# Two-layer conditioned transformer with s5, mla, gdn and nsa mixers

A Trainium2 kernel in Tile, and a series of changes to it. Each change is traced through the code, then its result is given.

The kernel runs a two-layer transformer over 256 tokens of width 2048, with four mixer branches and a feed-forward part per layer. Most intermediates live in one large SBUF tile, `self.ar`, cut into column ranges by offsets such as `A_TAB`, `A_ROT` and `A_OT`, while weights stream through pools such as `raw`, `rawa`, `rawm` and `accp`. Matmuls write PSUM tiles from `mmt` and from two pools that `mx` picks by `self.lane`, and ScalarE and VectorE copy the results out. Python generators interleave the modulation, table and gemm work in program order. Dependencies are tracked through the tiles and ranges that each instruction reads and writes, and `after` adds issue-order edges where the schedule needs them.

## The inputs

The reference program's inputs, by name, type and shape:

~~~text
x: float32 [1, 256, 2048]
c: float32 [1, 2048]
positions: int32 [1, 256]
w_ada: float32 [2, 2048, 12288]
b_ada: float32 [2, 12288]
norm_pre_mix: float32 [2, 2048]
norm_post_mix: float32 [2, 2048]
norm_pre_ffn: float32 [2, 2048]
norm_post_ffn: float32 [2, 2048]
w_in: float32 [2, 2048, 4564]
w_out: float32 [2, 2048, 2048]
gn_mla: float32 [2, 512]
gn_s5: float32 [2, 512]
gn_nsa: float32 [2, 512]
mla_q_norm: float32 [2, 384]
mla_w_uq: float32 [2, 384, 768]
mla_kv_norm: float32 [2, 256]
mla_w_ukv: float32 [2, 256, 1024]
s5_a_re: float32 [2, 32, 64]
s5_a_im: float32 [2, 32, 64]
s5_b_re: float32 [2, 32, 64, 16]
s5_b_im: float32 [2, 32, 64, 16]
s5_c_re: float32 [2, 32, 16, 64]
s5_c_im: float32 [2, 32, 16, 64]
s5_d: float32 [2, 512]
s5_log_step: float32 [2, 32]
s5_w_glu: float32 [2, 512, 512]
s5_b_glu: float32 [2, 512]
nsa_pos_k: float32 [2, 32, 128]
nsa_w1_k: float32 [2, 4096, 128]
nsa_w2_k: float32 [2, 128, 128]
nsa_pos_v: float32 [2, 32, 128]
nsa_w1_v: float32 [2, 4096, 128]
nsa_w2_v: float32 [2, 128, 128]
gdn_conv_w: float32 [2, 4, 1536]
gdn_a_log: float32 [2, 4]
gdn_dt_bias: float32 [2, 4]
gdn_o_norm: float32 [2, 128]
ffn_w_in: float32 [2, 2048, 11264]
ffn_conv_w: float32 [2, 3, 5632]
ffn_w_out: float32 [2, 5632, 2048]
~~~

## The kernel

This version passes the check below. Parts that the changes do not touch are left out, as marked.

~~~python
import itertools
import math
from contextlib import ExitStack
import numpy as np
import concourse.bacc as _bacc
import concourse.bass as bass
import concourse.tile as tile
from concourse import mybir
from concourse.bass_utils import run_bass_kernel_spmd
F32 = mybir.dt.float32
F32R = mybir.dt.float32r
BF = mybir.dt.bfloat16
I32 = mybir.dt.int32
AF = mybir.ActivationFunctionType
ALU = mybir.AluOpType
AX = mybir.AxisListType
PSUM = bass.MemoryType.PSUM
P = 128
D = 2048
S = 256
KT = D // P
DEPTH = 2
DFF = 5632
NF = DFF // P
EPS = 1e-6
THETA = 500000.0
NEG = -1e30
O_CQ, O_CKV, O_KPE, O_U, O_NQ, O_KC = 0, 384, 640, 704, 1216, 1728
O_NG, O_GQ, O_GK, O_GV, O_GZ, O_GA = 2496, 2508, 3020, 3532, 4044, 4556
IN_COLS = 4564
# ... lines 31 to 33 left out
MAGIC_ROUND = 12582912.0
PI_SAFE = 3.1415925
RSC = -8192.0
MBOOST = 300
BOOST = 2500
A_KVT = 0
A_SIL0 = A_KVT + 1704
A_GA = A_SIL0 + 1536
A_SIL1 = A_GA + 6160
A_GB = A_SIL1 + 1536
A_OT = A_GB + 7168
A_KEEP = A_OT + 4096
NA = A_KEEP + 1024
A_X = A_KVT
A_Z = A_X + 4096
A_GP = A_SIL1
FIRST = (O_U, O_U + 256, O_GQ, O_GK, O_GV)
PAIRS = FIRST + tuple(c + 256 for c in FIRST[2:]) + (O_GZ, O_GZ + 256, O_CQ, O_CQ + 256)
TOKEN_MAJOR = (((O_KC, 426),), ((O_KC + 426, 354), (O_GA, 8), (O_KPE, 64)), ((O_NQ, 512),))
MLA_Q = (((0, 1), 0, P), ((2, 3), 0, P), ((0, 1, 2, 3), P, 64))
A_TAB = A_SIL1
A_ROT = A_TAB + 4608
A_SCR, N_SCR = A_OT + 2048, 3072
A_GPF = A_SCR
AT = [A_ROT + g * 1024 for g in range(4)] + [A_Z + g * 1024 for g in range(5)] + [A_OT, A_OT + 1024]
OT = dict(s5=0, mla=1, gdn=2, nsa=3)
# ... lines 60 to 65 left out
NVEC = _o
KV_KC, KV_VC, KV_KS, KV_VS, KV_KW, KV_VW, KV_NG, KV_GAB, KV_KPE, KV_N = 0, 128, 256, 384, 512, 640, 768, 780, 788, 852
class Blocks:
    def __init__(self):
        self.at, self.n = {}, 0
    def add(self, k0, kn, *segs):
        w = kn * sum(n for _, n in segs)
        self.at[k0, kn, segs] = (self.n, w)
        self.n += P * w
    def lay(self, W):
        out = np.empty((W.shape[0], self.n), W.dtype)
        V = W.reshape(W.shape[0], -1, P, W.shape[2])
# ... lines 78 to 81 left out
def blocks():
    B = {nm: Blocks() for nm in ("w_in", "w_out", "ffn_w_in", "ffn_w_out", "w_ada", "mla_w_uq", "mla_w_ukv")}
# ... lines 84 to 111 left out
def layout(a):
    L = DEPTH
# ... lines 114 to 145 left out
class Region:
    def __init__(self, ar, at, size):
        self.ar, self.at, self.end = ar, at, at + size
    def __call__(self, *shape):
# ... lines 150 to 158 left out
class Ker:
    def __init__(self, ctx, tc, I, out):
        self.tc, self.nc, self.I, self.out = tc, tc.nc, I, out
        pool = lambda name, bufs, **kw: ctx.enter_context(tc.tile_pool(name=name, bufs=bufs, **kw))
        self.const = pool("const", 1)
        self.ar = self.const.tile([P, NA], F32, name="arena")
        self.x = self.ar[:, A_X:A_X + 4096].rearrange("p (t d) -> p t d", t=2)
        ht = self.const.tile([P, 8, 1024], F32, name="ht")
# ... lines 167 to 185 left out
        self.bg_credit = 0.0
    def reg(self, at, size):
        return Region(self.ar, at, size)
    def mm(self, out, lhsT, rhs, start, stop):
        self.nc.tensor.matmul(out, lhsT=lhsT, rhs=rhs, start=start, stop=stop)
    def tp(self, out, in_):
        k = in_.shape[0]
        self.nc.tensor.transpose(out, in_, self.ident[:k, :k])
    def mx(self, n=512):
        i = self.lane
        if i is None:
            i = self.turn = 1 - self.turn
        t = self.mxp[i].tile([P, 512], F32, name="mx%d" % i, tag="mx%d" % i)
        return t[:, :n]
    def mmt(self):
        return self.mmp.tile([P, 512], F32, name="mm", tag="mm")
    def sm(self, n, name="sm", dt=F32):
        return self.small.tile([P, n], dt, name=name, tag=f"{name}{n}")
    def rsqrt(self, v, y, a):
        nc = self.nc
        nc.vector.tensor_scalar(y.bitcast(I32), v.bitcast(I32), 1, None, op0=ALU.logical_shift_right)
        nc.vector.tensor_scalar(y.bitcast(I32), y.bitcast(I32), -1, 1597463007, op0=ALU.mult, op1=ALU.add)
        nc.vector.tensor_scalar(v, v, -0.5, None, op0=ALU.mult)
        for _ in range(3):
            nc.vector.tensor_tensor(a, y, y, op=ALU.mult)
            nc.vector.tensor_tensor(a, a, v, op=ALU.mult)
            nc.vector.scalar_tensor_tensor(y, a, 1.5, y, op0=ALU.add, op1=ALU.mult)
# ... lines 213 to 244 left out
    def constants(self):
        nc, c = self.nc, self.const
        I = self.I
        t = lambda shape, dt, name: c.tile(shape, dt, name=name)
# ... lines 249 to 291 left out
    def rope_tables(self):
        nc, c, I = self.nc, self.const, self.I
        self.rcos = c.tile([P, 2, 48], F32, name="rcos")
        self.rsin = c.tile([P, 2, 48], F32, name="rsin")
        r = self.reg(A_Z + 1024, 512)
        pi = r(2).bitcast(I32)
        nc.scalar.dma_start(pi, I["positions"])
        pf = r(2)
        nc.vector.tensor_copy(pf, pi)
        fr = r(48)
        nc.scalar.dma_start(fr, I["inv_freq"])
        ang = r(2, 48)
        for tt in range(2):
            nc.vector.tensor_scalar(ang[:, tt], fr, pf[:, tt:tt + 1], None, op0=ALU.mult)
        tmp = r(2, 48)
        self.sincos(ang, self.rsin, self.rcos, tmp)
    def condition(self):
        nc = self.nc
        self.condc = self.const.tile([P, KT], F32, name="condc")
        self.condz = self.reg(A_OT, 512)(KT, 32)
        cr, th = (self.small.tile([P, KT], F32, name=nm, tag=nm, bufs=1) for nm in ("ccr", "cth"))
# ... lines 313 to 318 left out
    def vectors(self):
        nc = self.nc
        self.vec = self.const.tile([P, DEPTH, NVEC], F32, name="vec")
# ... lines 322 to 325 left out
    def vs(self, l, nm):
        o, n = VEC[nm]
        return self.vec[:, l, o:o + n]
    def vcol(self, l, nm, j):
        o = VEC[nm][0] + j
        return self.vec[:, l, o:o + 1]
    def fconv(self, l, i, f):
        return self.vcol(l, "fconv", i * NF + f)
    def blk(self, nm, l, k0, kn, *segs):
        o, w = BLOCKS[nm].at[k0, kn, segs]
        src = self.I[nm]
        return bass.AP(tensor=src.tensor, offset=src.offset + l * BLOCKS[nm].n + o, ap=[[w, P], [1, w]])
    def wload(self, src):
        t = self.raw.tile([P, 1024], F32, name="raw", tag="raw")[:, :src.shape[-1]]
        with self.tc.high_priority(self.boost):
            self.last_load = self.nc.sync.dma_start(t, src)
        self.tick(self.bg_rate)
        with self.after(self.last_load):
            next(self.side, None)
        return t
    def tick(self, n):
        self.bg_credit += n
        while self.bg_credit >= 1.0:
            self.bg_credit -= 1.0
            with self.after(*([self.last_load] if self.paced else []), *self.turn_ins[:1]):
                next(self.bg, None)
    def split(self, src, hi, lo):
        self.nc.scalar.copy(hi.bitcast(F32R), src)
        self.nc.vector.tensor_sub(lo.bitcast(F32R), src, hi)
        return hi.bitcast(F32R), lo.bitcast(F32R)
    def wtile(self, src):
        return self.wsplit(self.wload(src))
    def after(self, *ins):
        ctx = ExitStack()
        for i in ins:
            ctx.enter_context(self.tc.issue_after(i.ins))
        return ctx
    def wsplit(self, t):
        h, lo = (p.tile([P, 1024], F32, name=nm, tag=nm)[:, :t.shape[-1]] for p, nm in ((self.whp, "wh"), (self.wlp, "wl")))
        self.turn_tiles += 1
        with self.tc.high_priority(self.boost), self.after(*(self.turn_ins if self.turn_tiles in (2, 3) else ())):
            return self.split(t, h, lo)
    def mm3(self, out, a, b, start, stop):
        self.mm(out, a[0], b[0], start, False)
        self.mm(out, a[0], b[1], False, False)
        self.mm(out, a[1], b[0], False, stop)
    def mload(self, src):
        t = self.rawm.tile([P, 1024], F32, name="rawm", tag="rawm")[:, :src.shape[-1]]
        with self.tc.high_priority(MBOOST):
            self.nc.sync.dma_start(t, src)
        return t
    def ada_mac(self, acc, w, kc):
        if kc == 0:
            self.nc.vector.tensor_scalar(acc, w, self.condc[:, kc:kc + 1], None, op0=ALU.mult)
        else:
            self.nc.vector.scalar_tensor_tensor(acc, w, self.condc[:, kc:kc + 1], acc, op0=ALU.mult, op1=ALU.add)
    def acct(self):
        return self.accp.tile([P, 1024], F32, name="acc", tag="acc")
    def ada(self, l, b):
        acc = self.acct()
        for kc in range(KT):
            if kc:
                yield
            w = self.rawa.tile([P, 1024], F32, name="rawa", tag="rawa")
            self.nc.sync.dma_start(w, self.blk("w_ada", l, kc, 1, (b * 1024, 1024)))
            self.ada_mac(acc, w, kc)
        cols = self.mx()
        tr = self.acct()
        nc = self.nc
        nc.vector.transpose(tr, acc)
        part = acc[:, 0:32]
        nc.vector.tensor_reduce(part, tr.rearrange("p (b j) -> p b j", j=32), axis=AX.X, op=ALU.add)
        pv = part.rearrange("p (c q) -> p c q", q=4)
# ... lines 399 to 402 left out
    def ada_quarter(self, q):
        nc = self.nc
        bank = self.mx()
        for kc in range(KT):
            pool, nm = ((self.rawa, "rawa"), (self.rawm, "rawm"), (self.accp, "acc"))[kc % 3]
            w = pool.tile([P, 1024], F32, name=nm, tag=nm)
            nc.sync.dma_start(w, self.blk("w_ada", 0, kc, 1, (q * 512, 512), (D + q * 512, 512)))
            for i in range(2):
                o = 64 * (kc % 2) + 32 * i
                self.mm(bank[o:o + 32], self.condz[:, kc], w[:, i * 512:(i + 1) * 512], kc < 2, kc >= KT - 2)
            if kc % 2 and kc < KT - 1:
                yield
        with self.first():
            r = self.small.tile([P, 512], F32, name="hf", tag="hf")
            nc.scalar.copy(r[:, 0:256], bank[:, 0:256])
            nc.vector.tensor_copy(r[:, 256:512], bank[:, 256:512])
            cols = self.mx(8)
            for c in range(4):
                self.mm(cols[:, 2 * c:2 * c + 2], r[:, c * P:(c + 1) * P], self.ident2[:, 0:64:32], True, True)
            cols = cols.rearrange("p (c i) -> p i c", i=2)
            for i in range(2):
                self.ada_out(0, 2 * i + q // 2, cols[:, i], 4 * (q % 2))
# ... lines 425 to 435 left out
    def ada_blocks(self, l, blocks):
        for b in blocks:
            yield from self.ada(l, b)
            if b % 6 == 5:
                self.gate_out(l, b // 6)
            yield
    def gate_out(self, l, which):
# ... lines 443 to 445 left out
        t = self.small.tile([P, 256], F32, name="gth", tag="gth")[:16, :P]
        nc.scalar.mul(t, ps, 1.0 / RSC)
        nc.sync.dma_start(self.gate[2 * l + which].rearrange("(j p) -> j p", p=P), t)
    def gate_rows(self, l, which):
        gp = self.reg((A_GP, A_GPF)[which], 2048)(2048)
        src = self.gate[2 * l + which]
        self.nc.sync.dma_start(gp, bass.AP(tensor=src.tensor, offset=src.offset, ap=[[0, P], [1, D]]))
        return gp
    def first(self):
        return self.tc.high_priority(BOOST + 1500)
    def row_rs(self, ss, n, eps=EPS):
        v = self.sm(ss.shape[-1], "rv")
        self.nc.vector.tensor_scalar(v, ss, 1.0 / n, eps, op0=ALU.mult, op1=ALU.add)
        y = self.sm(ss.shape[-1], "ry")
        self.rsqrt(v, y, self.sm(ss.shape[-1], "ra"))
        return y
    def set_diag(self, ss):
        r = self.rsqrt_cols(ss)
        for tt in range(2):
            i = self.nc.vector.tensor_scalar(self.diag[:, tt], self.ident, r[:, tt:tt + 1], 1.0 / RSC,
                                             op0=ALU.mult, op1=ALU.mult)
        return i
    def pre_norm(self, l, which):
        nc = self.nc
        for k2 in range(KT // 2):
# ... lines 471 to 478 left out
            h = self.small.tile([P, 512], F32, name="hf", tag="hf")
            o = k2 % 2 * 512
            hi, lo = (self.ht[4 * i + k2 // 2][:, o:o + 512] for i in range(2))
            for i in range(2):
# ... lines 483 to 485 left out
                sl = slice(i * 256, (i + 1) * 256)
                self.norm_ins = (nc.scalar.activation(h[:, sl], ps[:, sl], AF.Identity, bias=sh, scale=sc),)
            for sl in (slice(0, 256), slice(256, 512)) if k2 == 0 else (slice(0, 512),):
                (nc.scalar.copy if k2 else nc.vector.tensor_copy)(hi[:, sl].bitcast(F32R), h[:, sl])
                i = nc.vector.tensor_sub(lo[:, sl].bitcast(F32R), h[:, sl], hi[:, sl])
            if k2 == 0 and self.add_rest is not None:
                self.turn_ins = (i,) + self.turn_ins[1:]
                self.add_rest(i)
                self.add_rest = None
    def row_scale(self):
        nc = self.nc
        xT = self.ar[:, A_X:A_X + 4096]
        for i in range(4):
            nc.sync.dma_start(xT[:, i * 1024:(i + 1) * 1024], self.I["xT"][:, i * 1024:(i + 1) * 1024])
        r = self.reg(AT[7], 2048)
        sq, (v, y, a) = (r(512), r(512)), (r(256) for _ in range(3))
        ss = self.mx(256)
        for i in range(8):
            nc.scalar.activation(sq[i % 2], xT[:, i * 512:(i + 1) * 512], AF.Square)
            for j in range(2):
                self.mm(ss, self.ones, sq[i % 2][:, j * 256:(j + 1) * 256], i + j == 0, i + j == 8)
        nc.vector.tensor_scalar(v, ss, 1.0 / D, EPS, op0=ALU.mult, op1=ALU.add)
        self.rsqrt(v, y, a)
        for i in range(4):
            t = xT[:, i * 1024:(i + 1) * 1024].rearrange("p (k t) -> p k t", k=4)
            nc.vector.tensor_tensor(t, t, y[:, None, :].to_broadcast([P, 4, 256]), op=ALU.mult)
        self.xr = xT
    def norm_quarter(self, q):
        nc = self.nc
        for k2 in (2 * q, 2 * q + 1):
            h = self.small.tile([P, 512], F32, name="hf", tag="hf")
            o = k2 % 2 * 512
            hi, lo = (self.ht[4 * i + k2 // 2][:, o:o + 512] for i in range(2))
            for i in range(2):
                k = 2 * k2 + i
                sh, sc = (self.mod[:, 0, 2 * j + k // 8, k % 8:k % 8 + 1] for j in range(2))
                nc.vector.tensor_scalar(h[:, i * 256:(i + 1) * 256], self.xr[:, k * 256:(k + 1) * 256], sc, sh,
                                        op0=ALU.mult, op1=ALU.add)
            self.split(h, hi, lo)
    def norm_start(self, h):
        with self.first():
            for _ in range(2):
                next(h)
    def x_squares(self, tt, j):
        self.sq_accum(self.x[:, tt, j * 512:(j + 1) * 512], self.xx[:, tt * 4 + j:tt * 4 + j + 1])
    def x_stats(self):
        ss = self.sm(2, "ss")
        self.nc.vector.tensor_reduce(ss, self.xx.rearrange("p (t j) -> p t j", t=2), axis=AX.X, op=ALU.add)
        return ss
    def sq_accum(self, src, acc):
        junk = self.small.tile([P, 512], BF, name="junk", tag="junk", bufs=1)
        return self.nc.scalar.activation(junk[:, :src.shape[-1]], src, AF.Square, accum_out=acc)
    def post_block(self, ps, j, gp, sums, z, last, tts=(0, 1)):
        nc = self.nc
        for tt in tts:
            nc.vector.tensor_tensor(z[tt], ps[tt], gp[:, j * 512:(j + 1) * 512], op=ALU.mult)
            acc = lambda i: sums[:, i, tt, j:j + 1]
            self.sq_accum(ps[tt], acc(0))
            if not last:
                junk = self.small.tile([P, 512], F32, name="hf", tag="hf")
                nc.vector.scalar_tensor_tensor(junk, z[tt], 2.0, self.x[:, tt, j * 512:(j + 1) * 512],
                                               op0=ALU.mult, op1=ALU.mult, accum_out=acc(2))
                i = self.sq_accum(z[tt], acc(1))
        return None if last else i
    def block_sums(self):
        return self.small.tile([P, 3, 2, 4], F32, name="bs", tag="bs", bufs=1)
    def residual(self, sums, zs, done):
        nc = self.nc
        tot = self.small.tile([P, 3, 2], F32, name="bt", tag="bt", bufs=1)
# ... lines 555 to 566 left out
        def add(js, i):
            with self.after(i):
                for j in js:
                    for tt in range(2):
                        xs = self.x[:, tt, j * 512:(j + 1) * 512]
                        nc.vector.scalar_tensor_tensor(xs, zs[j][tt], r[:, tt:tt + 1], xs, op0=ALU.mult, op1=ALU.add)
        add(range(2), d)
        self.add_rest = lambda i: add(range(2, 4), i)
    def new_squares(self):
        with self.after(*self.norm_ins):
            for tt in range(2):
                for j in range(4):
                    self.x_squares(tt, j)
    def hk(self, k):
        return [self.ht[4 * i + k // 4][:, (k % 4) * 256:(k % 4 + 1) * 256].bitcast(F32R) for i in range(2)]
    def gemm_b(self, l, c0, nm=2):
        return self.finish(self.gemms_b(l, [(c0, self.mmt())], nm, KT))[0]
    @staticmethod
    def finish(gen):
        while True:
            try:
                next(gen)
            except StopIteration as e:
                return e.value
    def gemms_b(self, l, cols, nm, kc, tiles=False):
        kn = 1024 // (nm * P)
        parts = [[b[:, m * 256:(m + 1) * 256] for m in range(nm)] for _, b in cols]
# ... lines 594 to 608 left out
    def gemm_a(self, l, segs):
        N = sum(n for _, n in segs)
# ... lines 611 to 619 left out
    def spread(self, r, out):
        for i in range(r.shape[-1]):
            self.mm(out[:, i * P:(i + 1) * P], r[:, i:i + 1].to_broadcast([P, P]), self.ident, True, True)
    def norm_T(self, scr, chunks, banks, n, gains, outs):
        nc = self.nc
        ss = self.mx(2)
        i, m = 0, 2 * len(chunks)
        for bi, (b, w) in enumerate(banks):
            sq = scr[:, bi % 2 * 512:bi % 2 * 512 + w]
            nc.scalar.activation(sq, b, AF.Square)
            for j in range(w // P):
                self.mm(ss[:, j % 2:j % 2 + 1], sq[:, j * P:(j + 1) * P], self.ones[:, 0:1], i == 0, i == m - 1)
                i += 1
        R = self.mx(256)
        self.spread(self.row_rs(ss, n), R)
        for c, g, o in zip(chunks, gains, outs):
            nc.vector.scalar_tensor_tensor(o, c, g, R, op0=ALU.mult, op1=ALU.mult)
    def attn_probs(self, scr, parts, scale, gate, PT):
        nc = self.nc
        n = 0
        for tt in range(2):
            nk = (tt + 1) * P
            hb = 4 if tt == 0 else 2
            for h0 in range(0, 4, hb):
                self.tick(self.rates[2])
                ps = self.mx().rearrange("p (h k) -> p h k", h=hb)
                for j in range(hb):
                    for i, (q, k) in enumerate(parts):
                        self.mm(ps[:, j], q(h0 + j, tt), k(h0 + j)[:, :nk], i == 0, False)
                    self.mm(ps[:, j, tt * P:], self.identb, self.cmask, False, True)
                nb = self.sm(hb, "amx")
                nc.vector.tensor_reduce(nb, ps, axis=AX.X, op=ALU.max)
                nc.vector.tensor_scalar(nb, nb, -scale, None, op0=ALU.mult)
                e = scr[:, n % 2 * 512:n % 2 * 512 + 512]
                n += 1
                ev = e.rearrange("p (h k) -> p h k", h=hb)
                sums = self.sm(hb, "asm")
                for j in range(hb):
                    nc.scalar.activation(ev[:, j], ps[:, j], AF.Exp, bias=nb[:, j:j + 1], scale=scale,
                                         accum_out=sums[:, j:j + 1])
                nc.vector.reciprocal(sums, sums)
                if gate is not None:
                    nc.vector.tensor_tensor(sums, sums, gate[:, tt, h0:h0 + hb], op=ALU.mult)
                for j in range(hb):
                    nc.scalar.activation(ev[:, j], ev[:, j], AF.Identity, scale=sums[:, j:j + 1])
                tps = self.mx()
                for b in range(4):
                    self.tp(tps[:, b * P:(b + 1) * P], e[:, b * P:(b + 1) * P])
                tv = tps.rearrange("p (h b q) -> p h b q", h=hb, q=P)
                nc.scalar.copy(PT[:, h0:h0 + hb, tt:tt + 1 + tt], tv)
    def rope(self, scr, src, dst, cos, sin, nh, half):
        nc = self.nc
        w = 2 * nh * half
        a = scr[:, 0:w].rearrange("p (h i d) -> p h i d", i=2, d=half)
        b = scr[:, w:2 * w].rearrange("p (h i d) -> p h i d", i=2, d=half)
        cb = cos[:, None, :].to_broadcast([P, nh, half])
        sb = sin[:, None, :].to_broadcast([P, nh, half])
        for i in range(2):
            sl = slice(i * half, (i + 1) * half)
            nc.vector.tensor_tensor(a[:, :, i], src[:, :, sl], cb, op=ALU.mult)
            nc.vector.tensor_tensor(b[:, :, i], src[:, :, sl], sb, op=ALU.mult)
        nc.vector.tensor_tensor(dst[:, :, 0:half], a[:, :, 0], b[:, :, 1], op=ALU.subtract)
        nc.vector.tensor_tensor(dst[:, :, half:2 * half], a[:, :, 1], b[:, :, 0], op=ALU.add)
    def mla(self, l, cqn, r, kvt, oT):
        nc, I = self.nc, self.I
        qn, kn, vm = r(4, 256), r(4, 256), r(2, 512)
        qrT, krz = r(2, 256), r(2, 256)
        PT = r(4, 3, P)
        scr = r(1024)
        PTs = PT.rearrange("p h b q -> p (h b q)")
        qr, kr, rs = PTs[:, 0:512], PTs[:, 512:768], PTs[:, 768:1536]
# ... lines 691 to 695 left out
        def part(nm, nk, hs, per, d0, dn):
            t = self.mload(self.blk(nm, l, 0, nk, *[(h * per + d0, dn) for h in hs]))
            return t.rearrange("p (k n) -> p k n", k=nk)
        for hp in range(2):
            wq = part("mla_w_uq", 3, MLA_Q[hp][0], 192, 0, P)
            ps = self.mx()
            for j in range(2):
                for k in range(3):
                    self.mm(ps[:, j * 256:(j + 1) * 256], wq[:, k, j * P:(j + 1) * P], cqn[k], k == 0, k == 2)
            nc.scalar.copy(qn[:, 2 * hp:2 * hp + 2], ps.rearrange("p (h t) -> p h t", h=2))
        wq = part("mla_w_uq", 3, range(4), 192, P, 64)
        for tt in range(2):
# ... lines 708 to 713 left out
        for hp in range(2):
            ps = self.mx()
            for j in range(2):
                h = 2 * hp + j
                for k in range(2):
                    self.mm(ps[:, j * 256:(j + 1) * 256], wk[:, k, h * P:(h + 1) * P], cqn[3 + k], k == 0, k == 1)
            nc.scalar.copy(kn[:, 2 * hp:2 * hp + 2], ps.rearrange("p (h t) -> p h t", h=2))
        wk = part("mla_w_ukv", 2, range(4), 256, P, P)
        for tt in range(2):
            ps = self.mx()
            for k in range(2):
                self.mm(ps, cqn[3 + k][:, tt * P:(tt + 1) * P], wk[:, k], k == 0, k == 1)
            nc.scalar.copy(vm[:, tt], ps)
        for tt in range(2):
            self.rope(rs, kvt[:, tt, None, KV_KPE:KV_KPE + 64], kr[:, tt, 0:1], self.rcos[:, tt, 0:32],
                      self.rsin[:, tt, 0:32], 1, 32)
            nc.vector.tensor_copy(kr[:, tt, 1], kr[:, tt, 0])
        nc.gpsimd.memset(krz, 0.0)
        ps = self.mx()
        for hp in range(2):
            for tt in range(2):
                self.tp(ps[:, hp * 256 + tt * P:hp * 256 + (tt + 1) * P],
                        qr[:, tt, 2 * hp:2 * hp + 2].rearrange("p h d -> p (h d)"))
        nc.scalar.copy(qrT, ps.rearrange("p (h t) -> p h t", h=2))
        ps = self.mx(256)
        for tt in range(2):
            self.tp(ps[:, tt * P:(tt + 1) * P], kr[:, tt].rearrange("p h d -> p (h d)"))
        nc.scalar.copy(krz[0:64, 0], ps[0:64])
        nc.scalar.copy(krz[64:128, 1], ps[64:128])
        self.attn_probs(scr, [(lambda h, tt: qn[:, h, tt * P:(tt + 1) * P], lambda h: kn[:, h]),
                              (lambda h, tt: qrT[:, h // 2, tt * P:(tt + 1) * P], lambda h: krz[:, h % 2])],
                        (P + 64) ** -0.5, None, PT)
        for hp in range(2):
            ps = self.mx()
            for j in range(2):
                h = 2 * hp + j
                o = ps[:, j * 256:(j + 1) * 256]
                self.mm(o[:, 0:P], vm[:, 0, h * P:(h + 1) * P], PT[:, h, 0], True, True)
                for b in range(2):
                    self.mm(o[:, P:], vm[:, b, h * P:(h + 1) * P], PT[:, h, 1 + b], b == 0, b == 1)
            nc.scalar.copy(oT[:, hp * 512:(hp + 1) * 512], ps)
        chunks = [oT[:, j * 256:(j + 1) * 256] for j in range(4)]
        banks = [(oT[:, j * 512:(j + 1) * 512], 512) for j in range(2)]
        self.norm_T(scr, chunks, banks, 512, [self.vcol(l, "gn_mla", j) for j in range(4)],
                    [oT[:, j * 256:(j + 1) * 256] for j in range(4)])
    def nsa_compress(self, l, r, kvt, kT, kc, vb):
        nc, I = self.nc, self.I
        scr = r(192)
        for tt in range(2):
            v = kvt[:, tt, 0:768].rearrange("p (a b) -> p a b", a=3)[:, :, 0:32]
            self.rope(scr, v, v, self.rcos[:, tt, 32:48], self.rsin[:, tt, 32:48], 3, 16)
        kcT, vT = r(256), r(256)
        for j, o in ((KV_KC, kcT), (KV_VC, vT), (KV_KS, kT[:, 0]), (KV_KW, kT[:, 1])):
            ps = self.mx(256)
            for tt in range(2):
                self.tp(ps[:, tt * P:(tt + 1) * P], kvt[:, tt, j:j + P])
            nc.scalar.copy(o, ps)
        for nm, src in (("k", kcT), ("v", vT)):
            w2 = r(P)
            nc.sync.dma_start(w2, I["nsa_w2_" + nm][l])
            st = r(16, 18)
            nc.vector.tensor_copy(st[:, :, 0:16], src.rearrange("p (m q) -> p q m", q=16))
            nc.vector.tensor_copy(st[:, :, 16:18], self.vs(l, "pos_" + nm).rearrange("p (q h) -> p q h", h=2))
            acc = self.mx(256)
            for q0 in range(0, 16, 4):
                raw = self.mload(I["nsa_w1_" + nm][l, q0 // 4])
                for q in range(4):
                    self.mm(acc[:18], st[:, q0 + q], raw[:, q * 256:(q + 1) * 256], q0 + q == 0, q0 + q == 15)
            ab = r(256)[:18]
            nc.scalar.copy(ab, acc[:18])
            psT = self.mx()
            for i in range(2):
                self.tp(psT[:, i * 32:i * 32 + 18], ab[:, i * P:(i + 1) * P])
            a = r(2, 18)
            nc.vector.tensor_copy(a, psT[:, 0:64].rearrange("p (i n) -> p i n", i=2)[:, :, 0:18])
            pc = self.sm(1, "npc")
            nc.vector.tensor_tensor(pc, a[:, 0, 16:17], a[:, 1, 17:18], op=ALU.add)
            h, g = r(16), r(16)
            nc.vector.memset(h, 0.0)
            nc.vector.scalar_tensor_tensor(h[:, 0:15], a[:, 0, 0:15], pc, a[:, 1, 1:16], op0=ALU.add, op1=ALU.add)
            nc.scalar.activation(g, h, AF.Gelu_apprx_tanh)
            ps2 = self.mx()
            if nm == "k":
                self.mm(ps2[:, 0:16], w2, g, True, True)
                nc.vector.tensor_copy(kc, ps2[:, 0:16])
            else:
                nc.gpsimd.memset(vb, 0.0)
                self.mm(ps2[:15, 0:P], g[:, 0:15], w2, True, True)
                for h_ in range(4):
                    nc.scalar.copy(vb[32 * h_:32 * h_ + 15, h_], ps2[:15, 0:P])
    def nsa(self, l, r, nq, kvt, kT, kc, vb, oT):
        nc = self.nc
        scale = P ** -0.5
        gate = r(2, 12)
        nc.scalar.activation(gate, kvt[:, :, KV_NG:KV_NG + 12], AF.Tanh, scale=0.5)
        nc.vector.tensor_scalar(gate, gate, 0.5, 0.5, op0=ALU.mult, op1=ALU.add)
        qT, pcT = r(4, 256), r(2, P)
        PS_, PW = r(4, 3, P), r(4, 3, P)
        scr = r(1280)
        for tt in range(2):
            q = nq[:, tt].rearrange("p (h d) -> p h d", h=4)
            self.rope(scr, q[:, :, 0:32], q[:, :, 0:32], self.rcos[:, tt, 32:48], self.rsin[:, tt, 32:48], 4, 16)
            ps = self.mx()
            for h in range(4):
                self.tp(ps[:, h * P:(h + 1) * P], q[:, h])
            nc.scalar.copy(qT[:, :, tt * P:(tt + 1) * P], ps.rearrange("p (h d) -> p h d", h=4))
        for tt in range(2):
            ps = self.mx(64).rearrange("p (h n) -> p h n", h=4)
            for h in range(4):
                self.mm(ps[:, h], qT[:, h, tt * P:(tt + 1) * P], kc, True, True)
            e = scr[:, tt * P:(tt + 1) * P].rearrange("p (h n) -> p h n", h=4)
            nc.vector.memset(e, 0.0)
            ev = e[:, :, 0:15]
            nc.vector.scalar_tensor_tensor(ev, ps[:, :, 0:15], scale,
                                           self.cmadd[:, tt, None, 0:15].to_broadcast([P, 4, 15]),
                                           op0=ALU.mult, op1=ALU.add)
            nb = self.sm(4, "cmx")
            nc.vector.tensor_reduce(nb, ev, axis=AX.X, op=ALU.max)
            nc.vector.tensor_tensor(ev, ev, nb[:, :, None].to_broadcast([P, 4, 15]), op=ALU.subtract)
            nc.scalar.activation(ev, ev, AF.Exp)
            sums = self.sm(4, "csm")
            nc.vector.tensor_reduce(sums, ev, axis=AX.X, op=ALU.add)
            nc.vector.reciprocal(sums, sums)
            nc.vector.tensor_tensor(sums, sums, gate[:, tt, 0:4], op=ALU.mult)
            nc.vector.tensor_tensor(ev, ev, sums[:, :, None].to_broadcast([P, 4, 15]), op=ALU.mult)
            nc.vector.tensor_tensor(ev, ev, self.cm01[:, tt, None, 0:15].to_broadcast([P, 4, 15]), op=ALU.mult)
            ps = self.mx(P)
            self.tp(ps, e.rearrange("p h n -> p (h n)"))
            nc.scalar.copy(pcT[:, tt], ps)
        q = lambda h, tt: qT[:, h, tt * P:(tt + 1) * P]
        self.attn_probs(scr, [(q, lambda h: kT[:, 0])], scale, gate[:, :, 4:8], PS_)
        self.lane = None
        self.attn_probs(scr, [(q, lambda h: kT[:, 1])], scale, gate[:, :, 8:12], PW)
        for hp in range(2):
            ps = self.mx()
            for j in range(2):
                h = 2 * hp + j
                o = ps[:, j * 256:(j + 1) * 256]
                for tt in range(2):
                    oo = o[:, tt * P:(tt + 1) * P]
                    self.mm(oo, vb[:, h], pcT[:, tt], True, False)
                    for b in range(tt + 1):
                        self.mm(oo, kvt[:, b, KV_VS:KV_VS + P], PS_[:, h, tt + b], False, False)
                        self.mm(oo, kvt[:, b, KV_VW:KV_VW + P], PW[:, h, tt + b], False, b == tt)
            nc.scalar.copy(oT[:, hp * 512:(hp + 1) * 512], ps)
        chunks = [oT[:, j * 256:(j + 1) * 256] for j in range(4)]
        banks = [(oT[:, j * 512:(j + 1) * 512], 512) for j in range(2)]
        self.norm_T(scr, chunks, banks, 512, [self.vcol(l, "gn_nsa", j) for j in range(4)],
                    [oT[:, j * 256:(j + 1) * 256] for j in range(4)])
    def conv_silu(self, l, ps, j, out):
        nc = self.nc
        c = out
        w = lambda i: self.vcol(l, "conv", i * 12 + j)
        nc.scalar.activation(c, ps, AF.Identity, scale=w(3))
        for s in range(1, 4):
            nc.vector.scalar_tensor_tensor(c[:, s:], ps[:, :256 - s], w(3 - s), c[:, s:], op0=ALU.mult, op1=ALU.add)
        th = self.small.tile([P, 256], F32, name="gth", tag="gth")
        nc.scalar.activation(th, c, AF.Tanh, scale=0.5)
        nc.vector.scalar_tensor_tensor(out, th, 1.0, c, op0=ALU.add, op1=ALU.mult)
    def gdn_gates(self, l, kvt):
        nc = self.nc
        t = lambda name, n=8: self.small.tile([P, n], F32, name=name, tag=name, bufs=1)
# ... lines 876 to 880 left out
        nc.vector.scalar_tensor_tensor(ax, x, -1.0, x, op0=ALU.mult, op1=ALU.max)
        nc.scalar.activation(e, ax, AF.Exp, scale=-1.0)
        nc.vector.tensor_scalar(u, e, 1.0, None, op0=ALU.add)
        nc.vector.tensor_scalar(d, u, -1.0, None, op0=ALU.add)
# ... lines 885 to 911 left out
    def gdn_half(self, l, hp, r_, sil, G, on):
# ... lines 913 to 922 left out
        def to_token(i):
            ps = self.mx()
            for a, (h, tt) in enumerate(tiles):
                self.tp(ps[:, blk[a]], sil[i][:, h, tt * P:(tt + 1) * P])
            return ps
        def scaled(o, src, cols):
            for a in range(cols.shape[1]):
                nc.scalar.activation(o[:, a], src[:, a], AF.Identity, scale=cols[:, a:a + 1])
        def normed(i, name, scale):
            ps = to_token(i)
            ss = self.sm(4, "gss%d" % i)
# ... lines 934 to 943 left out
            return o
        def transposed(src, o, n=4):
            ps = self.mx(n * P)
            for a in range(n):
                self.tp(ps[:, blk[a]], src[:, blk[a]])
            nc.scalar.copy(o, ps)
# ... lines 950 to 974 left out
        LT = dec
# ... lines 976 to 998 left out
            def part(f, which, put):
                self.tick(self.rates[1])
                ps = self.mx(4 * n)
                for i, j in ends if which is None else ends[:which]:
                    for a in range(4):
                        f(ps, a, i, j)
                for i, j in ends if which is None else ends[:which]:
                    put(ps.rearrange("p (a n) -> p a n", n=n), i, j)
# ... lines 1007 to 1032 left out
        R = self.mx()
        self.spread(r, R)
        nc.vector.scalar_tensor_tensor(on, on, self.vcol(l, "gdn_o_norm", 0), R, op0=mul, op1=mul)
    def gdn_out_gate(self, ps, out):
        nc = self.nc
        th = self.small.tile([P, 256], F32, name="gth", tag="gth")
        nc.scalar.activation(th, ps, AF.Tanh, scale=0.5)
        nc.vector.scalar_tensor_tensor(th, th, 1.0, ps, op0=ALU.add, op1=ALU.mult)
        nc.vector.tensor_tensor(out, out, th, op=ALU.mult)
    def s5_tab(self):
        r = self.reg(A_TAB, 8704)
        return r(8, 2, P), r(16, 2, 64), r(8, 64), r(2, 16, P)
    def s5_tables(self, l, q, gs):
        nc, I = self.nc, self.I
        G, H, To, E = self.s5_tab()
# ... lines 1048 to 1085 left out
        bc = lambda ap: ap[:, :, None].to_broadcast([P, 16, 16])
        def cmul(orr, oii, ar, ai, xr, xi):
            TTm(tmp1, xr, bc(ar), mul)
            TTm(tmp2, xi, bc(ai), mul)
# ... lines 1090 to 1156 left out
    def s5_rotations(self, l, scr):
        nc = self.nc
        TTm = lambda o, a, b, op: nc.vector.tensor_tensor(o, a, b, op=op)
        mul, add, sub = ALU.mult, ALU.add, ALU.subtract
        E = self.s5_tab()[3]
        c2, s2 = self.s5r[:, 0], self.s5r[:, 1]
        Er, Ei = E[:, 0], E[:, 1]
        w1, w2 = (t.rearrange("p (e n) -> p e n", e=16) for t in scr)
        nc.vector.tensor_copy(Er[:, :, 0:1], c2[:, :, None])
        nc.vector.tensor_copy(Ei[:, :, 0:1], s2[:, :, None])
        n = 1
        while n < P:
            yield
            xr = Er[:, :, n - 1:n].to_broadcast([P, 16, n])
            xi = Ei[:, :, n - 1:n].to_broadcast([P, 16, n])
            lo, hi = slice(0, n), slice(n, 2 * n)
            TTm(w1[:, :, lo], Er[:, :, lo], xr, mul)
            TTm(w2[:, :, lo], Ei[:, :, lo], xi, mul)
            TTm(Er[:, :, hi], w1[:, :, lo], w2[:, :, lo], sub)
            if n > 16:
                yield
            TTm(w1[:, :, lo], Er[:, :, lo], xi, mul)
            TTm(w2[:, :, lo], Ei[:, :, lo], xr, mul)
            TTm(Ei[:, :, hi], w1[:, :, lo], w2[:, :, lo], add)
            n *= 2
    def s5(self, l, r, Uc, oT):
# ... lines 1183 to 1196 left out
        for qr in range(4):
# ... lines 1198 to 1202 left out
            V = []
# ... lines 1204 to 1257 left out
    def first_gemms(self, l):
        if l:
            return self.gemms_b(l, [(c, self.mmt()) for c in FIRST[:3]], 2, KT // 4)
        self.lane = 0
        return self.gemms_b(l, [(c, self.mmt() if i < 4 else self.mx()) for i, c in enumerate(FIRST)], 2, KT // 4, True)
    def mixers(self, l, first):
# ... lines 1264 to 1272 left out
        def conv(hp, i, ps):
            s = self.reg((A_SIL0, A_SIL1)[hp] + i * 512, 512)(2, 256)
            for j in range(2):
                self.conv_silu(l, ps[j], 4 * i + 2 * hp + j, s[:, j])
            return s
# ... lines 1278 to 1285 left out
        G = self.gdn_gates(l, kvt)
# ... lines 1287 to 1289 left out
        kc = self.small.tile([P, 16], F32, name="nkc", tag="nkc", bufs=1)
# ... lines 1291 to 1356 left out
    def ffn(self, l, last):
# ... lines 1358 to 1361 left out
        for g in range(NF // 4):
# ... lines 1363 to 1389 left out
            if not last and g == 2:
                self.side = self.s5_tables(l + 1, nc.sync, self.rawm.tile([P, 1024], F32, name="rawm", tag="rawm"))
# ... lines 1392 to 1440 left out
    def run(self):
        nc = self.nc
        self.mod = self.const.tile([P, DEPTH, 12, 8], F32, name="mod")
        self.s5m2 = self.const.tile([P, DEPTH, 16], F32, name="s5m2")
        self.s5r = self.const.tile([P, 2, 16], F32, name="s5r")
        self.xd = self.tc.dram_tile([S, D], F32, name="xd")
        self.gate = self.tc.dram_tile([2 * DEPTH, D], F32, name="gate")
        self.xx = self.const.tile([P, 8], F32, name="xx")
        self.condition()
        constants = self.constants()
        next(constants)
        next(constants)
        self.vectors()
        self.lane = 1
        a = self.ada_quarter(0)
        next(a)
        self.finish(constants)
        self.lane = 0
        self.row_scale()
        self.lane = 1
        self.finish(a)
        self.norm_quarter(0)
        tables = itertools.chain(self.s5_tables(0, nc.scalar, self.ar[:, AT[6]:AT[6] + 1024]),
                                 self.s5_rotations(0, (self.ar[:, AT[4]:AT[4] + 1024], self.ar[:, AT[5]:AT[5] + 1024])))
        g = self.first_gemms(0)
        for q in range(1, 4):
            self.lane = 1
            a = self.ada_quarter(q)
            n = len(FIRST)
            for i in range(n):
                next(g)
                for _ in range(8 * (i + 1) // n - 8 * i // n):
                    next(a, None)
                if q > 1:
                    self.lane = 0
                    next(tables, None)
                    next(tables, None)
                    self.lane = 1
            self.norm_quarter(q)
        self.lane = 0
        self.finish(tables)
        self.rope_tables()
        self.lane = 1
        self.boost = BOOST
        bg = ((((0, (4, 5, 8, 6, 9, 7)),), (0.5, 0.6, 1, 0.8)), (((0, (10, 11)), (1, (2, 0, 3, 1, 4, 5))), (0.6, 0, 0, 0.25)),
              (((1, (8, 6, 9, 7)),), (0.4, 0.3, 1, 0.6)), (((1, (10, 11)),), (0.5, 0, 0, 0.5)))
        for l in range(DEPTH):
            self.set_bg(bg[2 * l], False)
            if l:
                h, g = self.pre_norm(l, 0), self.first_gemms(l)
                self.norm_start(h)
                for _ in range(3):
                    next(g)
                    next(h, None)
            self.lane = None
            if l:
                self.new_squares()
# ... lines 1498 to 1503 left out
    def set_bg(self, bg, paced):
        blocks, self.rates = bg
        self.paced = paced
        self.bg_rate = self.rates[0]
        self.bg = self.seq([self.ada_blocks(a, b) for a, b in blocks])
    def drain(self):
        for _ in self.bg:
            pass
    @staticmethod
    def seq(gens):
        for g in gens:
            yield from g
BLOCKS = blocks()
def inv_freq_table():
    f = lambda half: np.float32(THETA) ** (-np.arange(half, dtype=np.float32) / np.float32(half))
    return np.concatenate([f(32), f(16)]).astype(np.float32)
def kernel(**inputs):
# ... lines 1521 to 1523 left out
    for k, v in arrays.items():
        aps[k] = nc.dram_tensor("in_%s_dram" % k, list(v.shape), mybir.dt.from_np(v.dtype), kind="ExternalInput").ap()
    x = arrays["x"]
    out = nc.dram_tensor("out_0_dram", list(x.shape), mybir.dt.from_np(x.dtype), kind="ExternalOutput").ap()
# ... lines 1528 to 1535 left out
~~~

## The check

Each version is built for the chip and then run in the instruction-level simulator with its race detector on. The run must end, and the outputs must be finite and agree with the reference within bounds. A version can fail by a data race (a PSUM bank conflict among them), a semaphore race, a deadlock, NaN or inf, wrong values, a read of memory that it has not written, or a refusal by the build. The simulator fills memory that was never written with NaN and refuses most reads of bytes that still belong to an earlier tile. Tile gives a tile its slot at its first write; tiles of one tag take their slots in the order in which the code first writes them, while other ready work may be reordered; a deadlock over slots is found when the kernel is built.

## Change 1, to the kernel above

~~~diff
--- before.py
+++ after.py
@@ -717,45 +717,69 @@
                 h = 2 * hp + j
                 for k in range(2):
                     self.mm(ps[:, j * 256:(j + 1) * 256], wk[:, k, h * P:(h + 1) * P], cqn[3 + k], k == 0, k == 1)
+                    yield
             nc.scalar.copy(kn[:, 2 * hp:2 * hp + 2], ps.rearrange("p (h t) -> p h t", h=2))
+            yield
         wk = part("mla_w_ukv", 2, range(4), 256, P, P)
+        yield
         for tt in range(2):
             ps = self.mx()
+            yield
             for k in range(2):
                 self.mm(ps, cqn[3 + k][:, tt * P:(tt + 1) * P], wk[:, k], k == 0, k == 1)
+                yield
             nc.scalar.copy(vm[:, tt], ps)
+            yield
         for tt in range(2):
             self.rope(rs, kvt[:, tt, None, KV_KPE:KV_KPE + 64], kr[:, tt, 0:1], self.rcos[:, tt, 0:32],
                       self.rsin[:, tt, 0:32], 1, 32)
+            yield
             nc.vector.tensor_copy(kr[:, tt, 1], kr[:, tt, 0])
+            yield
         nc.gpsimd.memset(krz, 0.0)
+        yield
         ps = self.mx()
+        yield
         for hp in range(2):
             for tt in range(2):
                 self.tp(ps[:, hp * 256 + tt * P:hp * 256 + (tt + 1) * P],
                         qr[:, tt, 2 * hp:2 * hp + 2].rearrange("p h d -> p (h d)"))
+                yield
         nc.scalar.copy(qrT, ps.rearrange("p (h t) -> p h t", h=2))
+        yield
         ps = self.mx(256)
+        yield
         for tt in range(2):
             self.tp(ps[:, tt * P:(tt + 1) * P], kr[:, tt].rearrange("p h d -> p (h d)"))
+            yield
         nc.scalar.copy(krz[0:64, 0], ps[0:64])
+        yield
         nc.scalar.copy(krz[64:128, 1], ps[64:128])
-        self.attn_probs(scr, [(lambda h, tt: qn[:, h, tt * P:(tt + 1) * P], lambda h: kn[:, h]),
+        yield
+        yield from self.attn_probs(scr, [(lambda h, tt: qn[:, h, tt * P:(tt + 1) * P], lambda h: kn[:, h]),
                               (lambda h, tt: qrT[:, h // 2, tt * P:(tt + 1) * P], lambda h: krz[:, h % 2])],
                         (P + 64) ** -0.5, None, PT)
+        yield
         for hp in range(2):
             ps = self.mx()
+            yield
             for j in range(2):
                 h = 2 * hp + j
                 o = ps[:, j * 256:(j + 1) * 256]
                 self.mm(o[:, 0:P], vm[:, 0, h * P:(h + 1) * P], PT[:, h, 0], True, True)
+                yield
                 for b in range(2):
                     self.mm(o[:, P:], vm[:, b, h * P:(h + 1) * P], PT[:, h, 1 + b], b == 0, b == 1)
+                    yield
             nc.scalar.copy(oT[:, hp * 512:(hp + 1) * 512], ps)
+            yield
         chunks = [oT[:, j * 256:(j + 1) * 256] for j in range(4)]
+        yield
         banks = [(oT[:, j * 512:(j + 1) * 512], 512) for j in range(2)]
+        yield
         self.norm_T(scr, chunks, banks, 512, [self.vcol(l, "gn_mla", j) for j in range(4)],
                     [oT[:, j * 256:(j + 1) * 256] for j in range(4)])
+        yield
     def nsa_compress(self, l, r, kvt, kT, kc, vb):
         nc, I = self.nc, self.I
         scr = r(192)
~~~

The change adds `yield` statements through the later part of `mla` and calls `attn_probs` there with `yield from`, which turns `mla` into a generator. Two things are to be checked: whether `attn_probs` returns an object that `yield from` can iterate, and whether the caller of `mla` runs the generator to its end so that `oT` is written before it is read.

`attn_probs` as printed has no `yield` and no `return`, so a call runs its loops and hands back `None`. The diff leaves that method alone. `yield from self.attn_probs(scr, ...` would therefore iterate `None`, which Python refuses with a `TypeError`, but only once something advances `mla` as far as that line.

Before the change no printed line of `mla` outside its helper `part` holds a `yield` or a `return`, so it reads as a plain method returning `None`. A caller given `None` cannot have passed it to `next`, `finish` or `yield from`, because each of them rejects it. The diff edits no caller, so the call now builds a generator object and executes none of the body, not even the lines above the first `yield`.

No weight load, rotation or softmax in the body of `mla` is traced. Neither `nc.scalar.copy(oT[:, hp * 512:(hp + 1) * 512], ps)` nor the closing `norm_T` is emitted, so all 1024 columns of `oT` keep older contents. The faulty `yield from` is never reached, nothing stops the build, and the output is computed without the branch's values.

Verdict: it gives wrong values.

Result: the version gave wrong values.

~~~text
output 0 (1, 256, 2048): relative error 8.289e-01 (under 2e-2 is asked for); farthest at (0, 47, 772): -3.3091702461242676 for 33.54355239868164
~~~

## Change 2, to the kernel above

~~~diff
--- before.py
+++ after.py
@@ -414,8 +414,7 @@
                 yield
         with self.first():
             r = self.small.tile([P, 512], F32, name="hf", tag="hf")
-            nc.scalar.copy(r[:, 0:256], bank[:, 0:256])
-            nc.vector.tensor_copy(r[:, 256:512], bank[:, 256:512])
+            nc.scalar.copy(r, bank)
             cols = self.mx(8)
             for c in range(4):
                 self.mm(cols[:, 2 * c:2 * c + 2], r[:, c * P:(c + 1) * P], self.ident2[:, 0:64:32], True, True)
~~~

The change replaces the two half-width copies of `bank` into `r`, one on the scalar and one on the vector engine, with one full-width scalar copy. Two things are to be checked: whether the matmuls have written all 128 partitions and 512 columns of `bank` before `nc.scalar.copy` reads it, and whether the `ident2` matmuls read `r` only after that copy completes.

`o = 64 * (kc % 2) + 32 * i` is 0 and 32 for even `kc`, 64 and 96 for odd. `self.condz[:, kc]` is 32 columns wide, so each matmul fills 32 partitions by 512 columns, and the four offsets cover all 128. `kc < 2` starts each quadrant once, and eight of the 32 matmuls accumulate there. The Trainium skill's PSUM page states that a starting matmul clears bits only in the quadrants it writes, so the starts at `kc` 1 spare partitions 0 to 63. The copy stands after the loop and is ordered behind every write to the bank it reads.

`r` is one `[P, 512]` tile, now filled by a single fp32 ScalarE copy. The four matmuls read columns `c * P:(c + 1) * P`, together 0 to 511, and each has a tracked read-after-write dependency on that instruction.

`cols` may need a slot of the same `mx` tag as `bank`. Its first write is a matmul that already waits for `r`, hence for the last read of `bank`, so the slot adds no new wait.

Verdict: it passes the check.

Result: the version passed the check.

## Change 3, to the kernel above

This one passes the check and is taken as given; a later change starts from it.

~~~diff
--- before.py
+++ after.py
@@ -403,9 +403,15 @@
     def ada_quarter(self, q):
         nc = self.nc
         bank = self.mx()
+        pools = ((self.rawa, "rawa"), (self.rawm, "rawm"), (self.accp, "acc"))
+        free = [A_OT + 1024] + (AT[7:9] if q else []) + (AT[:4] if q < 3 else [])
         for kc in range(KT):
-            pool, nm = ((self.rawa, "rawa"), (self.rawm, "rawm"), (self.accp, "acc"))[kc % 3]
-            w = pool.tile([P, 1024], F32, name=nm, tag=nm)
+            n = kc % (len(free) + 6)
+            if n < len(free):
+                w = self.reg(free[n], 1024)(1024)
+            else:
+                pool, nm = pools[(n - len(free)) % 3]
+                w = pool.tile([P, 1024], F32, name=nm, tag=nm)
             nc.sync.dma_start(w, self.blk("w_ada", 0, kc, 1, (q * 512, 512), (D + q * 512, 512)))
             for i in range(2):
                 o = 64 * (kc % 2) + 32 * i
~~~

## Change 4, to the kernel above

~~~diff
--- before.py
+++ after.py
@@ -506,10 +506,11 @@
                 self.mm(ss, self.ones, sq[i % 2][:, j * 256:(j + 1) * 256], i + j == 0, i + j == 8)
         nc.vector.tensor_scalar(v, ss, 1.0 / D, EPS, op0=ALU.mult, op1=ALU.add)
         self.rsqrt(v, y, a)
-        for i in range(4):
+        def scale(i):
             t = xT[:, i * 1024:(i + 1) * 1024].rearrange("p (k t) -> p k t", k=4)
             nc.vector.tensor_tensor(t, t, y[:, None, :].to_broadcast([P, 4, 256]), op=ALU.mult)
-        self.xr = xT
+        scale(0)
+        self.xr, self.scale = xT, scale
     def norm_quarter(self, q):
         nc = self.nc
         for k2 in (2 * q, 2 * q + 1):
~~~

The change makes `row_scale` scale only the first quarter of `xT` and store the scaling step as `self.scale` for the other quarters. Two things are to be checked: whether each quarter of `xT` is multiplied by `y` before `norm_quarter` reads it through `self.xr`, and whether `y` in the region at `AT[7]` is intact at every call of `scale`.

In `norm_quarter`, `k2` takes `2 * q` and `2 * q + 1`, and `k = 2 * k2 + i`, so quarter `q` reads chunks 4q to 4q + 3, which are columns 1024q to 1024q + 1023 of `self.xr`. `row_scale` now calls `scale(0)` alone, which multiplies columns 0 to 1023. The attribute `self.scale` is created by this diff, and the diff adds no call of it. Between `self.row_scale()` and the end of the loop, `run` calls `self.norm_quarter(0)` and `self.norm_quarter(q)` and has no call of `self.scale`. For `q` 1 to 3 the `tensor_scalar` thus reads 12 of the 16 chunks exactly as they were loaded from `I["xT"]`.

`y` occupies columns 1280 to 1535 of the region at `AT[7]`, behind two `sq` buffers of 512 and `v` of 256. The single call of `scale` directly follows `self.rsqrt(v, y, a)`, so `y` is intact there.

The first layer's normalised input therefore lacks the reciprocal root on 1536 of 2048 features. `self.split` passes these finite values into `ht`, and the gemms carry them to the output without any race or refusal.

Verdict: it gives wrong values.

Result: the version gave wrong values.

~~~text
output 0 (1, 256, 2048): relative error 1.985e-01 (under 2e-2 is asked for); farthest at (0, 251, 621): -11.993659973144531 for 0.8345205783843994
~~~

## Change 5, on top of change 3

This one passes the check and is taken as given; later changes start from it.

~~~diff
--- before.py
+++ after.py
@@ -351,7 +351,7 @@
                 next(self.bg, None)
     def split(self, src, hi, lo):
         self.nc.scalar.copy(hi.bitcast(F32R), src)
-        self.nc.vector.tensor_sub(lo.bitcast(F32R), src, hi)
+        self.last_lo = self.nc.vector.tensor_sub(lo.bitcast(F32R), src, hi)
         return hi.bitcast(F32R), lo.bitcast(F32R)
     def wtile(self, src):
         return self.wsplit(self.wload(src))
@@ -420,8 +420,7 @@
                 yield
         with self.first():
             r = self.small.tile([P, 512], F32, name="hf", tag="hf")
-            nc.scalar.copy(r[:, 0:256], bank[:, 0:256])
-            nc.vector.tensor_copy(r[:, 256:512], bank[:, 256:512])
+            nc.scalar.copy(r, bank)
             cols = self.mx(8)
             for c in range(4):
                 self.mm(cols[:, 2 * c:2 * c + 2], r[:, c * P:(c + 1) * P], self.ident2[:, 0:64:32], True, True)
@@ -512,10 +511,11 @@
                 self.mm(ss, self.ones, sq[i % 2][:, j * 256:(j + 1) * 256], i + j == 0, i + j == 8)
         nc.vector.tensor_scalar(v, ss, 1.0 / D, EPS, op0=ALU.mult, op1=ALU.add)
         self.rsqrt(v, y, a)
-        for i in range(4):
+        def scale(i):
             t = xT[:, i * 1024:(i + 1) * 1024].rearrange("p (k t) -> p k t", k=4)
             nc.vector.tensor_tensor(t, t, y[:, None, :].to_broadcast([P, 4, 256]), op=ALU.mult)
-        self.xr = xT
+        scale(0)
+        self.xr, self.scale = xT, scale
     def norm_quarter(self, q):
         nc = self.nc
         for k2 in (2 * q, 2 * q + 1):
@@ -528,6 +528,7 @@
                 nc.vector.tensor_scalar(h[:, i * 256:(i + 1) * 256], self.xr[:, k * 256:(k + 1) * 256], sc, sh,
                                         op0=ALU.mult, op1=ALU.add)
             self.split(h, hi, lo)
+        return self.last_lo
     def norm_start(self, h):
         with self.first():
             for _ in range(2):
@@ -1465,27 +1466,36 @@
         self.row_scale()
         self.lane = 1
         self.finish(a)
-        self.norm_quarter(0)
-        tables = itertools.chain(self.s5_tables(0, nc.scalar, self.ar[:, AT[6]:AT[6] + 1024]),
-                                 self.s5_rotations(0, (self.ar[:, AT[4]:AT[4] + 1024], self.ar[:, AT[5]:AT[5] + 1024])))
+        done = self.norm_quarter(0)
+        with self.after(done):
+            for i in range(1, 4):
+                self.scale(i)
+        tables = self.s5_tables(0, nc.scalar, self.ar[:, AT[6]:AT[6] + 1024])
+        rotations = self.s5_rotations(0, (self.ar[:, AT[4]:AT[4] + 1024], self.ar[:, AT[5]:AT[5] + 1024]))
         g = self.first_gemms(0)
         for q in range(1, 4):
             self.lane = 1
             a = self.ada_quarter(q)
+            if q == 3:
+                self.lane = 0
+                with self.after(done):
+                    self.finish(tables)
+                self.lane = 1
             n = len(FIRST)
             for i in range(n):
                 next(g)
                 for _ in range(8 * (i + 1) // n - 8 * i // n):
                     next(a, None)
-                if q > 1:
-                    self.lane = 0
-                    next(tables, None)
-                    next(tables, None)
-                    self.lane = 1
-            self.norm_quarter(q)
+                self.lane = 0
+                with self.after(done):
+                    for _ in range(2):
+                        next(tables if q < 3 else rotations, None)
+                self.lane = 1
+            done = self.norm_quarter(q)
         self.lane = 0
-        self.finish(tables)
-        self.rope_tables()
+        with self.after(done):
+            self.finish(rotations)
+            self.rope_tables()
         self.lane = 1
         self.boost = BOOST
         bg = ((((0, (4, 5, 8, 6, 9, 7)),), (0.5, 0.6, 1, 0.8)), (((0, (10, 11)), (1, (2, 0, 3, 1, 4, 5))), (0.6, 0, 0, 0.25)),
~~~

## Change 6, on top of change 5

~~~diff
--- before.py
+++ after.py
@@ -403,15 +403,9 @@
     def ada_quarter(self, q):
         nc = self.nc
         bank = self.mx()
-        pools = ((self.rawa, "rawa"), (self.rawm, "rawm"), (self.accp, "acc"))
-        free = [A_OT + 1024] + (AT[7:9] if q else []) + (AT[:4] if q < 3 else [])
         for kc in range(KT):
-            n = kc % (len(free) + 6)
-            if n < len(free):
-                w = self.reg(free[n], 1024)(1024)
-            else:
-                pool, nm = pools[(n - len(free)) % 3]
-                w = pool.tile([P, 1024], F32, name=nm, tag=nm)
+            pool, nm = ((self.rawa, "rawa"), (self.rawm, "rawm"), (self.accp, "acc"))[kc % 3]
+            w = pool.tile([P, 1024], F32, name=nm, tag=nm)
             nc.sync.dma_start(w, self.blk("w_ada", 0, kc, 1, (q * 512, 512), (D + q * 512, 512)))
             for i in range(2):
                 o = 64 * (kc % 2) + 32 * i
~~~

The change removes the arena ranges from `ada_quarter`, so every `w_ada` block goes through `rawa`, `rawm` and `acc` in rotation. Two things are to be checked: whether each slot of `rawa`, `rawm` and `acc` can be released before its next load without waiting on later work, and whether the `after(done)` edges fit the order in which lane 0 work first writes its `mx0` tiles.

`kc % 3` sends six of the sixteen blocks to `rawa` and five each to `rawm` and `acc`. Both matmuls that read `w` stand in the iteration that loads it, so the last reader of a tile is traced before the next load under its tag, even if a tag has one slot. Those matmuls need their load, `condz` and `bank`. The preceding `bank` and `cols` on lane 1 are read in the tail of the preceding `ada_quarter`. `s5_tables` for layer 0 is given `self.ar[:, AT[6]:AT[6] + 1024]` as its buffer, and `set_bg` starts the background `ada` only after this loop. A release thus waits on nothing later.

`done` is a VectorE `tensor_sub` returned by `norm_quarter`, and the edge applies to Vector instructions traced inside the block. Each edge points to an instruction already traced, the same direction as the first-write order of `mx0`. `norm_quarter` itself uses `hf`, `self.xr`, `self.mod` and `ht`, and no `mx` tile. Lane 0 readers queued behind `done` therefore proceed once it issues, and their slots return without a circle.

Verdict: it passes the check.

Result: the version passed the check.
